# A change to a kernel

A Trainium2 kernel in raw Bass. Each change is traced through the code before it is run; then its result is given, and at the end why.

## The inputs

From the reference program:

~~~python
D_MODEL = 1024
BATCH = 1
SEQ = 512
DEPTH = 2
GRID_W = 64
CTX_LEN = 256
N_MIXERS = 3
RW_HEAD = 64
RW_HEADS = D_MODEL // RW_HEAD
RW_DECAY_LORA = 64
RW_AAA_LORA = 64
RW_GATE_LORA = 128
AT_HEAD = 128
AT_Q_HEADS = D_MODEL // AT_HEAD
AT_KV_HEADS = 2
Q_BLOCK = 128
ROPE_BASE = 10000.0
NA_HEAD = 64
NA_HEADS = D_MODEL // NA_HEAD
WIN_H = 8
WIN_W = 16
D_FF = -(-8 * D_MODEL // (3 * 256)) * 256
N_RWKV = len(range(0, DEPTH, N_MIXERS))
N_GQA = len(range(1, DEPTH, N_MIXERS))
N_NA = len(range(2, DEPTH, N_MIXERS))
RMS_EPS = 1e-6
LNX_EPS = 64e-5
NORM_EPS = 1e-12
kernel_name = "hybrid_rwkv7_gqa_natten_prefix_dit"
~~~

The reference program's inputs, by name, type and shape:

~~~text
x: float32 [1, 512, 1024]
c: float32 [1, 1024]
ctx: float32 [1, 256, 1024]
c_ctx: float32 [1024]
mod_w: float32 [2, 1024, 6144]
mod_b: float32 [2, 6144]
norm_mix: float32 [2, 1024]
norm_ffn: float32 [2, 1024]
ff_w1: float32 [2, 1024, 2816]
ff_w3: float32 [2, 1024, 2816]
ff_w2: float32 [2, 2816, 1024]
rw_mu: float32 [1, 6, 1024]
rw_wr: float32 [1, 1024, 1024]
rw_wk: float32 [1, 1024, 1024]
rw_wv: float32 [1, 1024, 1024]
rw_wo: float32 [1, 1024, 1024]
rw_w0: float32 [1, 2, 1024]
rw_w1: float32 [1, 2, 1024, 64]
rw_w2: float32 [1, 2, 64, 1024]
rw_a0: float32 [1, 2, 1024]
rw_a1: float32 [1, 2, 1024, 64]
rw_a2: float32 [1, 2, 64, 1024]
rw_g1: float32 [1, 1024, 128]
rw_g2: float32 [1, 128, 1024]
rw_kk: float32 [1, 1024]
rw_ka: float32 [1, 1024]
rw_rk: float32 [1, 16, 64]
rw_lnx_g: float32 [1, 1024]
rw_lnx_b: float32 [1, 1024]
at_wq: float32 [1, 1024, 1024]
at_wk: float32 [1, 1024, 256]
at_wv: float32 [1, 1024, 256]
at_wo: float32 [1, 1024, 1024]
at_gq: float32 [1, 128]
at_gk: float32 [1, 128]
na_wqkv: float32 [0, 1024, 3072]
na_wo: float32 [0, 1024, 1024]
na_gq: float32 [0, 64]
na_gk: float32 [0, 64]
na_rpb: float32 [0, 16, 15, 31]
~~~

## The kernel

This version passes the check below. Parts that the changes do not touch are left out, as marked.

~~~python
from contextlib import ExitStack
import numpy as np
import concourse.bass as bass
from concourse import mybir
F32 = mybir.dt.float32
F32R = mybir.dt.float32r
ALU = mybir.AluOpType
ACT = mybir.ActivationFunctionType
AX = mybir.AxisListType.X
P = 128
D = 1024
CT = D // P
CTX, LAT = 256, 512
TOK = CTX + LAT
SEGS = ((0, CTX), (CTX, LAT))
# ... lines 16 to 34 left out
    def __init__(self, eng, sem):
        self.eng, self.sem, self.off, self.n, self.outer = eng, sem, 0, 0, []
# ... lines 37 to 47 left out
def signal(eng, ins, sem, value):
    ins.then_inc(sem, 1)
    eng.wait_ge(sem, value)
# ... lines 51 to 61 left out
class Core:
    def __init__(self, nc, ctx):
        self.nc, self.ctx, self.count = nc, ctx, 0
    def sb(self, name, shape):
        return self.ctx.enter_context(self.nc.sbuf_tensor(name, shape, F32))
    def sem(self, name):
        return self.ctx.enter_context(self.nc.semaphore(name))
# ... lines 69 to 71 left out
class Modulation:
    def __init__(self, c, ctx, d, name, deep):
        sb = lambda n, s: ctx.enter_context(c.nc.sbuf_tensor(f"{name}_{n}", s, F32))
        sem = lambda n: ctx.enter_context(c.nc.semaphore(f"{name}_{n}"))
        self.c, self.nc, self.deep = c, c.nc, deep
        self.raw = [sb(f"raw{s}", [P, 4, MOD_W]) for s in range(deep)]
        self.row = sb("row", [P, MOD_W])
        self.loaded = [sem(f"loaded{s}") for s in range(deep)]
        self.product, self.copied, self.turned, self.stored = (sem(n) for n in ("product", "row_copied", "turned", "stored"))
        self.src = d["mod_w"].rearrange("l (k p) e -> l p k e", p=P)
        self.first = 0
# ... lines 83 to 87 left out
        l, at = n // (MOD_BLOCKS // 2), n % (MOD_BLOCKS // 2) * MOD_W
# ... lines 89 to 109 left out
    def copy(self, act, n):
        m = n - self.first
        act.wait_ge(self.product, 2 * m + 2)
        need(act, self.turned, m)
        self.nc.scalar.copy(self.row[:], self.bank(m)[:, 0:MOD_W]).then_inc(self.copied, 1)
    def store(self, dve, n):
        m, c = n - self.first, self.c
        dve.wait_ge(self.turned, m + 1)
        mod = c.mod[:].rearrange("p l m r -> p (l m) r")
# ... lines 119 to 121 left out
    def gain(self, dve, l, kind, base, r):
# ... lines 123 to 125 left out
def opening(c, d, a, spilled):
    nc = c.nc
    T = TOK // P
    with ExitStack() as ctx:
        sb = lambda n, s: ctx.enter_context(nc.sbuf_tensor(n, s, F32))
        sem = lambda n: ctx.enter_context(nc.semaphore(n))
        rows = [sb(f"par_rows{n}", [P, P]) for n in range(3)]
        xt, xs, h = sb("xt", [P, T, D]), sb("x_scaled", [P, T, D]), sb("x_channels", [P, CT, TOK])
        squares, std = sb("x_squares", [P, T]), sb("x_std", [P, T])
# ... lines 135 to 139 left out
        squared, rooted, inverted, scaled = (sem(n) for n in ("x_squared", "x_rooted", "x_inverted", "x_was_scaled"))
# ... lines 141 to 161 left out
        with nc.Block() as block:
# ... lines 163 to 233 left out
            def _(dve):
# ... lines 235 to 267 left out
                for r in range(2):
                    mods.gain(v, 0, 0, PNM, r).then_inc(gains, 1)
                dve.wait_ge(gains, 2)
                for k in range(CT):
                    dve.wait_ge(s_turned, k + 1)
                    v.tensor_scalar(a[:, k, CTX + 2:TOK + 2], scaled_bank(k)[1][:, 0:LAT], c.gain[:, 0, 0, 0, k:k + 1],
                                    c.mod[:, 0, k, 0:1], ALU.mult, ALU.add).then_inc(a_lat, 1)
# ... lines 275 to 277 left out
            def _(act):
# ... lines 279 to 282 left out
                for t in range(T):
                    if t in (0, 2):
                        act.wait_ge(x_loaded[t // 2], 16)
                    nc.scalar.activation(xs[:, t, :], xt[:, t, :], ACT.Square, accum_out=squares[:, t:t + 1]).then_inc(squared, 1)
                act.wait_ge(squared, T)
                nc.scalar.activation(std[:], squares[:], ACT.Sqrt, scale=1.0 / D, bias=c.eps[:, 0:1]).then_inc(rooted, 1)
# ... lines 289 to 291 left out
                for k in range(CT):
                    act.wait_ge(s_turned, k + 1)
                    nc.scalar.activation(a[:, k, 1:CTX + 1], scaled_bank(k)[0][:, 0:CTX], ACT.Identity,
                                         scale=c.gain[:, 0, 0, 1, k:k + 1], bias=c.mod[:, 0, k, 1:2]).then_inc(a_ctx, 1)
# ... lines 296 to 361 stand in the diff
        self.nc = c.nc
        self.raw, self.hi, self.lo = sb("raw", F32), sb("hi", F32R), sb("lo", F32R)
        self.loaded, (self.rounded, self.rest, self.product) = c.weight_sems[0:2], c.weight_sems[2:5]
        self.at, self.loads = c.weight_units, c.weight_loads
        c.weight_units, c.weight_loads = c.weight_units + units, [c.weight_loads[s] + loads[s] for s in range(2)]
# ... lines 367 to 376 left out
    def subtract(self, eng, n, s, k_tiles):
        eng.wait_ge(self.rounded, self.at + n + 1)
# ... lines 379 to 381 left out
def three_passes(pe, out, w, x, first, last):
    pe.matmul(out, w[0], x[0], start=first, stop=False)
    pe.matmul(out, w[0], x[1], start=False, stop=False)
    return pe.matmul(out, w[1], x[0], start=False, stop=last)
def rwkv_inputs(c, d, a, xx, hidden, full, dram):
    nc = c.nc
    with ExitStack() as ctx:
        sb = lambda n, s, dt=F32: ctx.enter_context(nc.sbuf_tensor(n, s, dt))
        sem = lambda n: ctx.enter_context(nc.semaphore(n))
        w = SplitWeights(c, ctx, "proj", CT, 3 * (CT + 1), (15, 14))
        mods = Modulation(c, ctx, d, "mod1", 3)
        mods.first = MOD_EARLY
# ... lines 394 to 406 left out
        AHEAD = 6
        def mods_after(u):
            counts = [4 if n % (CT + 1) == CT else 1 for n in range(UNITS - 1)] + [0]
            first = MOD_EARLY + AHEAD + sum(counts[:u])
            return list(range(first, min(first + counts[u], MOD_BLOCKS)))
        class Unit:
            def __init__(self, first, i=0):
                if isinstance(i, int):
                    first, i = first + 2 * i, 0
                self.i, self.n, self.s = i, first + 2 * i, first % 2
                self.loads = first // 2 + i + (1 if first >= (CT, 2 * CT + 1)[self.s] else 0)
                self.first = first
# ... lines 419 to 460 left out
        with nc.Block() as block:
# ... lines 462 to 501 left out
            def _(pe):
                class Pe(Part):
                    eng = pe
                    def product(self, u, q, tile):
# ... lines 506 to 513 left out
                        first = static and tile in (0, CT)
# ... lines 515 to 523 left out
                    def mod(self, n):
# ... lines 525 to 530 left out
            def _(dve):
                v = nc.vector
                class Dve(Part):
                    eng = dve
                    def shift(self, k):
                        v.tensor_tensor(xx[:, k, :], a[:, k, 0:PAD], a[:, k, 2:PAD + 2], ALU.add).then_inc(shifted, 1)
                        dve.wait_ge(shifted, 2 * k + 1)
                        v.scalar_tensor_tensor(xx[:, k, :], xx[:, k, :], 0.5, a[:, k, 1:PAD + 1], ALU.mult, ALU.subtract)\
                            .then_inc(shifted, 1)
                        dve.wait_ge(shifted, 2 * k + 2)
                    def mod(self, n):
# ... lines 542 to 593 left out
            def _(pool):
                class Pool(Part):
                    eng = pool
                    def mix(self, q, k, s):
                        m = CT * q + k
                        pool.wait_ge(mix_rounded, m + 1)
                        signal(pool, nc.gpsimd.tensor_tensor(column(mix_lo[q % 2], k), full[s][:],
                                                             column(mix_hi[q % 2], k).bitcast(F32), ALU.subtract), mix_rest, m + 1)
                schedule(Pool())
# ... lines 603 to 606 left out
    def __init__(self, g):
        self.g, self.t, self.j = g, g // PER_PAIR, g % PER_PAIR
        self.third, self.parity, self.pair = g % 3, g % 2, self.t % 2
        self.lowest = (GROUP * self.j, (0, 8, 4)[self.j])
# ... lines 611 to 615 left out
    def __init__(self):
        self.total, self.number, self.key = {}, {}, {}
# ... lines 618 to 623 left out
def recurrence(c, d, dram, hidden, full):
    nc = c.nc
    with ExitStack() as ctx:
        sb = lambda n, s: ctx.enter_context(nc.sbuf_tensor(n, s, F32))
        sem = lambda n: ctx.enter_context(nc.semaphore(n))
# ... lines 629 to 642 left out
        ident, centre = sb("ident_heads", [P, CH]), sb("centre_heads", [P, CH])
# ... lines 644 to 656 left out
        tables, masks_loaded, stored = sem("head_tables"), sem("masks_loaded"), sem("pair_stored")
# ... lines 658 to 671 left out
        before = lambda e: ep[0][:, :, 0:CH] if e == 0 else ep[1][:, :, 1:]
        through = lambda e: ep[0][:, :, 1:] if e == 0 else ep[1][:, :, 0:CH]
# ... lines 674 to 971 left out
        with nc.Block() as block:
# ... lines 973 to 1201 left out
                    def spread(self, bank, norm):
                        for i in range(TOK // P):
                            for h in range(2):
                                mm = pe.matmul(tokens_of(bank)[half(h), i * P:(i + 1) * P],
                                               norm[:, 2 * i + h:2 * i + h + 1].to_broadcast([P, CH]), c.ident[:],
                                               start=True, stop=True)
                        return mm
# ... lines 1209 to 1246 left out
            def _(dve):
                v = nc.vector
                class Dve(Part):
# ... lines 1250 to 1285 left out
                    def feature(self, t, name):
# ... lines 1287 to 1339 left out
                        elif name == "gated":
                            after(dve, use, t, "gate", "y_bonus")
                            need(dve, stored, 16 * t)
                            ins = v.tensor_tensor(gated[:], y_sb[:], tokens_of(work(use, "side", t, "gate")), ALU.mult)
# ... lines 1344 to 1356 left out
            def _(act):
                a = nc.scalar
                class Act(Part):
# ... lines 1360 to 1386 left out
                    def feature(self, t, name):
# ... lines 1388 to 1397 left out
                        elif name in ("sigmoid0", "sigmoid1", "sigmoid2", "sigmoid3"):
# ... lines 1399 to 1405 left out
                            ins = a.activation(dst[:], tokens_of(work(use, "side", t, name.replace("sigmoid", "map"))), ACT.Sigmoid,
                                               bias=col((PW0, PW0 + CT, PA0, PA0 + CT)[m], t))
# ... lines 1408 to 1428 left out
                        elif name == "y_root":
                            after(act, use, t, "y_sum")
                            ins = a.activation(norm_y[:], work(use, "side", t, "y_sum")[:, 0:2 * (TOK // P)], ACT.Sqrt,
                                               scale=1.0 / CH, bias=c.eps[:, 1:2])
# ... lines 1433 to 1436 left out
            def _(pool):
                g = nc.gpsimd
                class Pool(Part):
                    def diag(self, G):
# ... lines 1441 to 1444 left out
                        for e in range(2):
                            at = G.lowest[e]
                            ins = g.tensor_tensor(diag[G.parity][:, e], ident[:].unsqueeze(1).to_broadcast([P, GROUP, CH]),
# ... lines 1448 to 1463 left out
                    def feature(self, t, name):
# ... lines 1465 to 1467 left out
                        if name in ("b_gate0", "b_gate1"):
                            e = int(name[6])
                            after(pool, use, t, f"key_gate{e}", "kk_scale")
                            ins = g.tensor_tensor(b_in[s][e][:], b_in[s][e][:], kk[:], ALU.mult)
                        elif name in ("k_gate0", "k_gate1"):
                            e = int(name[6])
                            after(pool, use, t, f"key_gate{e}")
                            ins = g.tensor_tensor(k_in[s][e][:], k_in[s][e][:], k_s[s][:], ALU.mult)
                        elif name == "k_sum":
                            after(pool, use, t, "k_gate0", "k_gate1", "kk_sum")
                            ins = g.tensor_tensor(tmp[:], k_in[s][0][:], k_in[s][1][:], ALU.add)
                        elif name in ("r_decay0", "r_decay1"):
# ... lines 1480 to 1484 left out
                            ins = g.tensor_tensor(ar[s][e][:, :, 1, :], chunks(r_s[s]), through(e), ALU.mult)
# ... lines 1486 to 1488 left out
                                g.tensor_copy(ends[s][:, 0, :], ep[0][:, :, CH:CH + 1].rearrange("p n o -> p (n o)"))
                                ins = g.tensor_copy(ends[s][:, 1, :], ep[1][:, :, 0:1].rearrange("p n o -> p (n o)"))
                        ins.then_inc(features["pool"], 1)
# ... lines 1492 to 1498 stand in the diff
    with ExitStack() as ctx:
        w = SplitWeights(c, ctx, name, CT, CT, (CT // 2, CT // 2))
        added = ctx.enter_context(nc.semaphore(f"{name}_added"))
        if from_dram:
            x_hi, x_lo, h_loaded = (ctx.enter_context(nc.semaphore(f"{name}_{n}")) for n in (
                "rhs_rounded", "rhs_rest", "residual_loaded"))
            x_loaded = [ctx.enter_context(nc.semaphore(f"{name}_rhs_loaded{n}")) for n in range(2)]
            whole = ctx.enter_context(nc.sbuf_tensor(f"{name}_rhs", [P, CT, TOK], F32))
        view = weight.rearrange("(k p) e -> p k e", p=P)
        with nc.Block() as block:
            @block.sync
            def _(sp):
                def pair(i):
                    for s in range(2):
                        cols = slice(s * P, s * P + P) if isinstance(i, int) else bass.ds((2 * i + s) * P, P)
                        w.load(sp, 2 * i + s, s, view[:, :, cols])
                        if from_dram and isinstance(i, int):
                            part = slice(4 * s, 4 * s + 4)
                            sp.dma_start(whole[:, part, :], from_dram[0][:, part, :]).then_inc(x_loaded[s], 16)
                    if from_dram and isinstance(i, int):
                        sp.dma_start(h[:], from_dram[1]).then_inc(h_loaded, 16)
                by_two(sp, 0, CT // 2, pair)
            @block.tensor
            def _(pe):
                def pair(i):
                    for s in range(2):
                        n = 2 * i + s
                        pe.wait_ge(w.rest, w.at + n + 1)
# ... lines 1527 to 1534 left out
                        mm.then_inc(w.product, 1)
                by_two(pe, 0, CT // 2, pair)
            @block.scalar
            def _(act):
                def pair(i):
                    for s in range(2):
                        w.round(act, 2 * i + s, s, i, CT)
                        if from_dram and isinstance(i, int):
# ... lines 1543 to 1549 stand in the diff
                    dve.wait_ge(w.product, w.at + m + 1)
                    for q, (at, width) in enumerate(segs):
                        r = 1 if at == 0 else 0
                        gate = c.mod[:, layer, :, r][:, bass.ds(gate_row + m, 1)]
# ... lines 1554 to 1567 left out
                    pair(0)
                    dve.wait_ge(h_loaded, 16)
                    by_two(dve, 1, CT // 2, pair)
                else:
# ... lines 1572 to 1578 stand in the diff
    HT = FT // 2
    UP, UNITS = 2 * HT, 2 * HT + CT
    at0 = segs[0][0]
    with ExitStack() as ctx:
# ... lines 1583 to 1589 stand in the diff
            "activated", "multiplied", "g_rounded", "g_rest", "added"))
        up = [d[n][layer].rearrange("(k p) e -> p k e", p=P) for n in ("ff_w1", "ff_w3")]
        down = d["ff_w2"][layer].rearrange("(k p) e -> p k e", p=P)
        def halves(eng, tile, outputs):
# ... lines 1594 to 1601 left out
        with nc.Block() as block:
            @block.sync
            def _(sp):
                def tile(half, m, parity):
                    col = (half * HT + m) * P
                    cols = slice(col, col + P) if isinstance(m, int) else bass.ds(col, P)
                    for s in range(2):
                        w.load(sp, UNITS * half + 2 * m + s, s, up[s][:, :, cols])
                def outputs(half, j):
                    for s in range(2):
                        col = (2 * j + s) * P
                        cols = slice(col, col + P) if isinstance(j, int) else bass.ds(col, P)
                        w.load(sp, UNITS * half + UP + 2 * j + s, s, down[:, half * HT:(half + 1) * HT, cols])
# ... lines 1615 to 1626 stand in the diff
                                                  (hi[:, k, at:at + width], lo[:, k, at:at + width]),
                                                  k == 0, k == CT - 1)
                        mm.then_inc(w.product, 1)
                def outputs(half, j):
                    for s in range(2):
                        pe.wait_ge(w.rest, w.at + UNITS * half + UP + 2 * j + s + 1)
                        if not isinstance(j, int):
                            pe.wait_ge(added, ns * (CT * half + 2 * j + s - 1))
                        for k in range(HT):
# ... lines 1636 to 1639 left out
                            for q, (at, width) in enumerate(segs):
                                g = slice(at - at0, at - at0 + width)
                                mm = three_passes(pe, c.bank[4 + 2 * s + q][:, 0:width],
                                                  (w.hi[s][:, k, :], w.lo[s][:, k, :]),
# ... lines 1644 to 1649 stand in the diff
                def finish(half, m, parity, s):
                    t = HT * half + m
                    if s == 0:
                        act.wait_ge(w.product, w.at + UNITS * half + 2 * m + 1)
# ... lines 1654 to 1657 left out
                    else:
                        act.wait_ge(multiplied, t + 1)
                        at = bass.ds(m, 1) if not isinstance(m, int) else slice(m, m + 1)
                        signal(act, nc.scalar.copy(g_hi[:, at, :].rearrange("p o t -> p (o t)"), prod[:]),
                               g_rounded, t + 1)
                def tile(half, m, parity):
                    for s in range(2):
# ... lines 1665 to 1679 stand in the diff
                    t = HT * half + m
                    dve.wait_ge(w.product, w.at + UNITS * half + 2 * m + 2)
                    dve.wait_ge(activated, t + 1)
                    for q, (at, width) in enumerate(segs):
                        g = slice(at - at0, at - at0 + width)
                        ins = nc.vector.tensor_tensor(prod[:, g], c.bank[4 * parity + 2 + q][:, 0:width], silu[:, g], ALU.mult)
# ... lines 1686 to 1691 left out
                def add(half, m, s):
                    dve.wait_ge(w.product, w.at + UNITS * half + UP + m + 1)
                    for q, (at, width) in enumerate(segs):
                        r = 1 if at == 0 else 0
                        gate = c.mod[:, layer, :, r][:, bass.ds(40 + m, 1)]
                        signal(dve, nc.vector.scalar_tensor_tensor(
                            h[:, m, at:at + width], c.bank[4 + 2 * s + q][:, 0:width], gate, h[:, m, at:at + width],
                            ALU.mult, ALU.add), added, ns * (CT * half + m) + q + 1)
                def tile(half, m, parity):
                    for s in range(2):
                        w.subtract(dve, UNITS * half + 2 * m + s, s, CT)
# ... lines 1703 to 1710 stand in the diff
                    for s in range(2):
                        w.subtract(dve, UNITS * half + UP + 2 * j + s, s, HT)
                        if not isinstance(j, int):
# ... lines 1714 to 1723 stand in the diff
    with ExitStack() as ctx:
# ... lines 1725 to 1738 stand in the diff
        wk = d["at_wk"][0].rearrange("(k p) e -> p k e", p=P)
        wq = d["at_wq"][0].rearrange("(k p) e -> p k e", p=P)
        def segs_of(n):
            return SEGS if isinstance(n, int) and n < KV_HEADS else SEGS[1:]
        def steps(eng, step, order=None):
# ... lines 1744 to 1753 left out
        with nc.Block() as block:
            @block.sync
            def _(sp):
                sp.dma_start(wv[:], d["at_wv"][0].rearrange("(k p) e -> p k e", p=P)).then_inc(v_loaded, 16)
                for s in range(2):
                    w.load(sp, s, s, wk[:, :, s * P:(s + 1) * P])
                for t, s in ((cos, "k_cos"), (sin, "k_sin"), (swap, "k_swap")):
                    sp.dma_start(t[:], d[s]).then_inc(tables, 16)
                with sp.Fori(0, HEADS // 2) as i:
                    for s in range(2):
                        w.load(sp, 2 * i + s + KV_HEADS, s, wq[:, :, bass.ds((2 * i + s) * P, P)])
# ... lines 1765 to 1782 stand in the diff
                        pe.wait_ge(w.rest, w.at + n + 1)
                        need(pe, copied, n - 1)
                        for kt in range(CT):
# ... lines 1786 to 1789 left out
                        mm.then_inc(w.product, 1)
                    if there(n - 1):
                        pe.wait_ge(squared, n)
# ... lines 1793 to 1796 left out
                        mm.then_inc(summed, 1)
                    if there(n - 2):
                        if isinstance(n, int) and n == KV_HEADS:
                            pe.wait_ge(tables, 48)
                        pe.wait_ge(normed, n - 1)
                        need(pe, rotated, n - 2)
                        for b in range(2):
                            mm = pe.matmul(c.bank[4][half(b), 0:LAT], swap[half(b), half(b)], raw[s][half(b), CTX:TOK],
                                           start=True, stop=True)
                        mm.then_inc(swapped, 1)
# ... lines 1807 to 1820 stand in the diff
                    if there(n - 1):
                        act.wait_ge(summed, n)
                        need(act, normed, n - 1)
                        for at, width in segs_of(n - 1):
                            ins = nc.scalar.activation(std[:, at:at + width], c.bank[5 + (at > 0)][:, 0:width], ACT.Sqrt,
                                                       scale=1.0 / P, bias=c.eps[:, 0:1])
                        ins.then_inc(rooted, 1)
                    if there(n):
                        act.wait_ge(w.product, w.at + n + 1)
                        need(act, rotated, n - 1)
                        need(act, summed, n - 1)
                        for at, width in segs_of(n):
                            ins = nc.scalar.copy(raw[s][:, at:at + width], c.bank[2 * s + (at > 0)][:, 0:width])
                        signal(act, ins, copied, n + 1)
                        at = segs_of(n)[0][0]
                        nc.scalar.activation(sq[s][:, at:], raw[s][:, at:], ACT.Square).then_inc(squared, 1)
# ... lines 1837 to 1844 stand in the diff
                        w.subtract(pool, n + 1, 1 - s, CT)
                steps(pool, step)
            @block.vector
            def _(dve):
                order = Order(dve, order_sem)
                v_ = nc.vector
                def step(n, s, i=None):
# ... lines 1852 to 1865 left out
                    if there(n - 1):
                        at = segs_of(n - 1)[0][0]
                        gain = PGK if at == 0 else PGQ
                        dve.wait_ge(rooted, n)
                        order(v_.reciprocal(std[:, at:], std[:, at:]))
# ... lines 1871 to 1877 stand in the diff
    QT = LAT // P
    T = TOK // P
    HALF = TOK // 2
# ... lines 1881 to 1883 left out
    with ExitStack() as ctx:
        sb = lambda n, s: ctx.enter_context(nc.sbuf_tensor(n, s, F32))
        sem = lambda n: ctx.enter_context(nc.semaphore(n))
# ... lines 1887 to 1889 left out
        scored, maxed, expd, scaled, turned, copied, out_ready, out_rounded, out_rest, order = (
# ... lines 1891 to 1896 left out
        with nc.Block() as block:
# ... lines 1898 to 1938 left out
            def _(act):
# ... lines 1940 to 1944 left out
                def copy(n):
                    h, at = n // QT, n % QT * P
                    act.wait_ge(turned, n + 1)
                    need(act, out_ready, h - 1)
                    signal(act, nc.scalar.copy(pt[h % 2][:, :, at:at + P].rearrange("p (b s) t -> p b s t", b=2),
                                               c.banks[:, 4:6, 0:HALF].rearrange("p b (s t) -> p b s t", t=P)), copied, n + 1)
# ... lines 1951 to 1964 left out
            def _(dve):
                step = Order(dve, order)
                v_ = nc.vector
# ... lines 1968 to 1972 left out
                def scale(n):
                    s = n % 3
                    dve.wait_ge(expd, n + 1)
                    step(v_.reciprocal(rec[:, s:s + 1], den[:, s:s + 1]))
                    signal(dve, v_.tensor_scalar(prob[s][:], prob[s][:], rec[:, s:s + 1], None, ALU.mult), scaled, n + 1)
                def rest(h):
# ... lines 1979 to 1990 left out
def store(c, h, out):
    nc = c.nc
    T = LAT // P
    with ExitStack() as ctx:
        y = ctx.enter_context(nc.sbuf_tensor("y_rows", [P, T, D], F32))
        turned, copied, stored = (ctx.enter_context(nc.semaphore(n)) for n in ("out_turned", "out_turned_copied", "stored"))
        rows = out[0].rearrange("(t p) e -> t p e", p=P)
        with nc.Block() as block:
            @block.tensor
            def _(pe):
                for t in range(T):
                    for q in range(2):
                        n = 2 * t + q
                        if n >= 4:
                            pe.wait_ge(copied, n - 3)
                        for k in range(4):
                            mm = pe.transpose(c.bank[n % 4][:, k * P:(k + 1) * P],
                                              h[:, 4 * q + k, CTX + t * P:CTX + (t + 1) * P], c.ident[:])
                        mm.then_inc(turned, 1)
            @block.vector
            def _(dve):
                for n in range(2 * T):
                    dve.wait_ge(turned, n + 1)
                    nc.vector.tensor_copy(y[:, n // 2, 512 * (n % 2):512 * (n % 2) + 512], c.bank[n % 4][:])\
                        .then_inc(copied, 1)
            @block.sync
            def _(sp):
                for t in range(T):
                    sp.wait_ge(copied, 2 * t + 2)
                    sp.dma_start(rows[t], y[:, t, :]).then_inc(stored, 16)
                sp.wait_ge(stored, 16 * T)
def backbone(nc, d, out):
    with ExitStack() as ctx:
        c = Core(nc, ctx)
        c.banks = ctx.enter_context(nc.psum_tensor("banks", [P, 8, 512], F32))
        c.bank = [c.banks[:, n, :] for n in range(8)]
        c.pair = [c.banks[:, n:n + 2, :].rearrange("p b s -> p (b s)") for n in (4, 6)]
        c.ident, c.ones_head, c.ones = c.sb("ident", [P, P]), c.sb("ones_head", [P, P]), c.sb("ones", [P, P])
        c.fold = c.sb("fold", [P, 2])
        c.par, c.mod, c.gain = c.sb("par", [P, NPAR]), c.sb("mod", [P, 2, 48, 2]), c.sb("gain", [P, 2, 2, 2, CT])
        c.cond, c.eps = c.sb("cond", [P, CT, 32]), c.sb("eps", [P, 2])
        rkv_dram = [nc.dram_tensor(n, [P, CT, TOK], F32, kind="Internal").ap() for n in ("r_all", "k_all", "v_all", "mixed_all")]
# ... lines 2033 to 2041 stand in the diff
        with nc.sbuf_tensor("hidden", [P, 3, TOK], F32) as hidden, nc.sbuf_tensor("mix_full0", [P, PAD], F32) as full0, \
                nc.sbuf_tensor("mix_full1", [P, PAD], F32) as full1:
            full = (full0, full1)
            with nc.sbuf_tensor("shifted", [P, CT, PAD], F32) as xx, nc.sbuf_tensor("normed", [P, CT, PAD + 2], F32) as a:
                opening(c, d, a, spill)
# ... lines 2047 to 2061 stand in the diff
        "rw_ka", "rw_rk", "rw_lnx_g", "rw_lnx_b", "at_wq", "at_wk", "at_wv", "at_wo", "at_gq", "at_gk"]
def shape_tables():
    f = np.float32
    i, j = np.indices((P, P))
# ... lines 2066 to 2103 left out
~~~

## The check

Each version is built for the chip and then run in the instruction-level simulator with its race detector on. The run must end, and the outputs must be finite and agree with the reference within bounds. A version can fail by a data race, a semaphore race, a deadlock, NaN or inf, wrong values, a read of memory that it has not written, or a refusal by the build. The simulator fills memory that was never written with NaN and refuses most reads of bytes that still belong to an earlier tile.

## Change 1, to the kernel above

~~~diff
--- before.py
+++ after.py
@@ -296,66 +296,83 @@
                 for n in (8, 9):
                     mods.copy(act, n)
 class Norm:
-    def __init__(self, c, ctx, name, h, layer, kind, hi, lo, segs):
-        sb = lambda n, s: ctx.enter_context(c.nc.sbuf_tensor(f"{name}_{n}", s, F32))
-        self.c, self.h, self.layer, self.kind, self.hi, self.lo, self.segs = c, h, layer, kind, hi, lo, segs
-        self.std, self.scaled = sb("std", [P, TOK]), sb("scaled", [P, 2, TOK])
-        self.full = sb("full", [P, 2, TOK])
-        (self.squared, self.summed, self.rooted, self.inverted, self.normed, self.written, self.rounded,
+    LATENT, CONTEXT = 4, 5
+    def __init__(self, c, h, layer, kind, hi, lo, segs):
+        self.c, self.nc, self.h, self.layer, self.kind, self.hi, self.lo, self.segs = c, c.nc, h, layer, kind, hi, lo, segs
+        self.at0 = segs[0][0]
+        self.blocks = range(self.at0 // P, TOK // P)
+        self.x, self.pool_sum, self.rows = c.norm_x, c.norm_acc, c.norm_rows
+        (self.squared, self.pooled, self.summed, self.rooted, self.inverted, self.spread_done, self.normed, self.rounded,
          self.rest) = c.norm_sems
-        self.tiles, self.before = CT * c.norms, c.norm_segs
-        c.norms, c.norm_segs = c.norms + 1, c.norm_segs + len(segs)
-        self.number = c.norms
-        self.at0 = segs[0][0]
-        self.banks = {CTX: c.bank[6], 0: c.bank[7]}
+        self.number, self.steps = c.norms, c.norm_steps
+        self.tiles = CT * self.number
+        c.norms, c.norm_steps = c.norms + 1, c.norm_steps + CT * len(segs)
+    def clear(self, pool):
+        self.nc.gpsimd.memset(self.pool_sum[:], 0.0).then_inc(self.pooled, 1)
+    def square(self, act, m, s):
+        act.wait_ge(self.pooled, 7 * self.number + 1 + m)
+        act.activation(self.x[:, s:s + 1, self.at0:], self.h[:, bass.ds(m, 1), self.at0:], ACT.Square).then_inc(self.squared, 1)
+    def accumulate(self, pool, m, s):
+        pool.wait_ge(self.squared, self.tiles + 1 + m)
+        pool.wait_ge(self.pooled, 7 * self.number + 1 + m)
+        pool.tensor_tensor(self.pool_sum[:, self.at0:], self.pool_sum[:, self.at0:], self.x[:, s, self.at0:], ALU.add)\
+            .then_inc(self.pooled, 1)
+    def table(self, act):
+        act.activation(self.rows[:, CT - 1:CT], self.c.eps[:, 0:1], ACT.Sqrt)
+    def last_squares(self, act):
+        for b in range(2):
+            act.activation(self.x[:, b, self.at0:], self.h[:, CT - 2 + b, self.at0:], ACT.Square).then_inc(self.squared, 1)
+    def sums(self, pe):
+        c = self.c
+        pe.wait_ge(self.pooled, 7 * (self.number + 1))
+        for n, i in enumerate(self.blocks):
+            pe.matmul(c.bank[n][:, 0:1], self.pool_sum[:, i * P:(i + 1) * P], c.ones[:, 0:1], start=True, stop=False)
+        for b in range(2):
+            pe.wait_ge(self.squared, self.tiles + CT - 1 + b)
+            for n, i in enumerate(self.blocks):
+                mm = pe.matmul(c.bank[n][:, 0:1], self.x[:, b, i * P:(i + 1) * P], c.ones[:, 0:1], start=False, stop=(b == 1))
+        mm.then_inc(self.summed, 1)
+    def root(self, act):
+        n = len(self.blocks)
+        act.wait_ge(self.summed, self.number + 1)
+        act.activation(self.rows[:, 0:n], self.c.banks[:, 0:n, 0], ACT.Sqrt, scale=1.0 / D, bias=self.c.eps[:, 0:1])\
+            .then_inc(self.rooted, 1)
+    def invert(self, dve):
+        n = len(self.blocks)
+        dve.wait_ge(self.rooted, self.number + 1)
+        dve.reciprocal(self.rows[:, 0:n], self.rows[:, 0:n]).then_inc(self.inverted, 1)
+    def spread(self, pe):
+        pe.wait_ge(self.inverted, self.number + 1)
+        for n, i in enumerate(self.blocks):
+            out = self.spread_of(0 if i < CTX // P else CTX)
+            at = i * P if i < CTX // P else i * P - CTX
+            mm = pe.matmul(out[:, at:at + P], self.rows[:, n:n + 1].to_broadcast([P, P]), self.c.ident[:], start=True, stop=True)
+        mm.then_inc(self.spread_done, 1)
+    def spread_of(self, at):
+        return self.c.bank[self.CONTEXT if at == 0 else self.LATENT]
+    def scale(self, dve, k):
+        dve.wait_ge(self.spread_done, self.number + 1)
+        if k >= 3:
+            dve.wait_ge(self.rest, self.steps + len(self.segs) * (k - 2))
+        for at, n in self.segs:
+            r = 1 if at == 0 else 0
+            dve.scalar_tensor_tensor(self.x[:, k % 3, at:at + n], self.h[:, k, at:at + n],
+                                     self.c.gain[:, self.layer, self.kind, r, k:k + 1], self.spread_of(at)[:, 0:n],
+                                     ALU.mult, ALU.mult).then_inc(self.normed, 1)
+    def shift(self, k, at):
+        return self.c.mod[:, self.layer, 24 * self.kind + k, (1 if at == 0 else 0):(2 if at == 0 else 1)]
+    def high(self, act, k):
+        for q, (at, n) in enumerate(self.segs):
+            act.wait_ge(self.normed, self.steps + len(self.segs) * k + q + 1)
+            act.activation(self.hi[:, k, at:at + n], self.x[:, k % 3, at:at + n], ACT.Identity, bias=self.shift(k, at))\
+                .then_inc(self.rounded, 1)
+    def low(self, dve, k):
+        for q, (at, n) in enumerate(self.segs):
+            dve.wait_ge(self.rounded, self.steps + len(self.segs) * k + q + 1)
+            dve.scalar_tensor_tensor(self.lo[:, k, at:at + n], self.x[:, k % 3, at:at + n], self.shift(k, at),
+                                     self.hi[:, k, at:at + n].bitcast(F32), ALU.add, ALU.subtract).then_inc(self.rest, 1)
     def ready(self, pe, k):
-        pe.wait_ge(self.rest, self.tiles + k + 1)
-    def sums(self, pe):
-        for k in range(CT):
-            pe.wait_ge(self.squared, self.tiles + k + 1)
-            for at, n in self.segs:
-                mm = pe.matmul(self.banks[at][:, 0:n], self.c.ones[:], self.full[:, k % 2, at:at + n],
-                               start=(k == 0), stop=(k == CT - 1))
-            mm.then_inc(self.summed, 1)
-    def squares(self, act):
-        for k in range(CT):
-            if k >= 2:
-                act.wait_ge(self.summed, self.tiles + k - 1)
-            signal(act, act.activation(self.full[:, k % 2, self.at0:], self.h[:, k, self.at0:], ACT.Square),
-                   self.squared, self.tiles + k + 1)
-    def write(self, act):
-        c, ns, at0 = self.c, len(self.segs), self.at0
-        act.wait_ge(self.summed, self.tiles + CT)
-        for at, n in self.segs:
-            act.activation(self.std[:, at:at + n], self.banks[at][:, 0:n], ACT.Sqrt, scale=1.0 / D,
-                           bias=c.eps[:, 0:1]).then_inc(self.rooted, 1)
-        for k in range(CT):
-            act.wait_ge(self.normed, self.tiles + k + 1)
-            if k >= 2:
-                act.wait_ge(self.rest, self.tiles + k - 1)
-            for at, n in self.segs:
-                r = 1 if at == 0 else 0
-                act.activation(self.full[:, k % 2, at:at + n], self.scaled[:, k % 2, at:at + n], ACT.Identity,
-                               scale=c.gain[:, self.layer, self.kind, r, k:k + 1],
-                               bias=c.mod[:, self.layer, 24 * self.kind + k, r:r + 1]).then_inc(self.written, 1)
-            act.wait_ge(self.written, CT * self.before + ns * (k + 1))
-            act.copy(self.hi[:, k, at0:TOK], self.full[:, k % 2, at0:]).then_inc(self.rounded, 1)
-    def scale(self, dve):
-        ns, at0 = len(self.segs), self.at0
-        def scale(k):
-            if k >= 2:
-                dve.wait_ge(self.written, CT * self.before + ns * (k - 1))
-            dve.tensor_tensor(self.scaled[:, k % 2, at0:], self.h[:, k, at0:], self.std[:, at0:], ALU.mult)\
-                .then_inc(self.normed, 1)
-        dve.wait_ge(self.rooted, self.before + ns)
-        signal(dve, dve.reciprocal(self.std[:, at0:], self.std[:, at0:]), self.inverted, self.number)
-        scale(0)
-        for k in range(CT):
-            if k + 1 < CT:
-                scale(k + 1)
-            dve.wait_ge(self.rounded, self.tiles + k + 1)
-            dve.tensor_tensor(self.lo[:, k, at0:TOK], self.full[:, k % 2, at0:], self.hi[:, k, at0:TOK].bitcast(F32),
-                              ALU.subtract).then_inc(self.rest, 1)
+        pe.wait_ge(self.rest, self.steps + len(self.segs) * (k + 1))
 class SplitWeights:
     def __init__(self, c, ctx, name, k_tiles, units, loads):
         sb = lambda n, dt: [ctx.enter_context(c.nc.sbuf_tensor(f"{name}_{n}{s}", [P, k_tiles, P], dt)) for s in range(2)]
@@ -1492,7 +1509,7 @@
                 pool.wait_ge(tables, 6)
                 pool.wait_ge(masks_loaded, 64)
                 schedule(Pool())
-def dense(c, name, weight, hi, lo, segs, h, layer, gate_row, from_dram=None):
+def dense(c, name, weight, hi, lo, segs, h, layer, gate_row, norm, from_dram=None):
     nc = c.nc
     ns = len(segs)
     at0 = segs[0][0]
@@ -1543,7 +1560,17 @@
                             act.wait_ge(x_loaded[s], 16)
                             for k in range(4 * s, 4 * s + 4):
                                 signal(act, nc.scalar.copy(hi[:, k, at0:TOK], whole[:, k, at0:TOK]), x_hi, k + 1)
+                        if not isinstance(i, int):
+                            act.wait_ge(added, ns * (2 * i + s - 1))
+                            norm.square(act, 2 * i + s - 2, s)
                 by_two(act, 0, CT // 2, pair)
+                norm.table(act)
+            @block.gpsimd
+            def _(pool):
+                norm.clear(pool)
+                with pool.Fori(1, CT // 2) as i:
+                    for s in range(2):
+                        norm.accumulate(pool, 2 * i + s - 2, s)
             @block.vector
             def _(dve):
                 def add(m, s):
@@ -1572,7 +1599,7 @@
                     by_two(dve, 0, CT // 2, pair)
                 add(CT - 2, 0)
                 add(CT - 1, 1)
-def feed_forward(c, d, h, hi, lo, layer, segs):
+def feed_forward(c, d, h, hi, lo, layer, segs, norm, following=None):
     nc = c.nc
     name = f"ffn{layer}"
     ns = len(segs)
@@ -1583,7 +1610,6 @@
         sb = lambda n, s: ctx.enter_context(nc.sbuf_tensor(f"{name}_{n}", s, F32))
         sem = lambda n: ctx.enter_context(nc.semaphore(f"{name}_{n}"))
         w = SplitWeights(c, ctx, name, HT, 2 * UNITS, (UNITS, UNITS))
-        norm = Norm(c, ctx, f"norm_{name}", h, layer, 1, hi, lo, segs)
         g_hi, g_lo = (ctx.enter_context(nc.sbuf_tensor(f"{name}_{n}", [P, HT, TOK - at0], F32R)) for n in ("g_hi", "g_lo"))
         silu, prod = sb("silu", [P, TOK - at0]), sb("gated", [P, TOK - at0])
         activated, multiplied, g_rounded, g_rest, added = (sem(n) for n in (
@@ -1615,12 +1641,23 @@
                 halves(sp, tile, outputs)
             @block.tensor
             def _(pe):
+                def first_tile():
+                    for k in range(CT):
+                        norm.ready(pe, k)
+                        for s in range(2):
+                            if k == 0:
+                                pe.wait_ge(w.rest, w.at + s + 1)
+                            for q, (at, width) in enumerate(segs):
+                                mm = three_passes(pe, c.bank[2 * s + q][:, 0:width], (w.hi[s][:, k, :], w.lo[s][:, k, :]),
+                                                  (hi[:, k, at:at + width], lo[:, k, at:at + width]), k == 0, k == CT - 1)
+                            if k == CT - 1:
+                                mm.then_inc(w.product, 1)
                 def tile(half, m, parity):
+                    if isinstance(m, int) and half == 0:
+                        return first_tile()
                     for s in range(2):
                         pe.wait_ge(w.rest, w.at + UNITS * half + 2 * m + s + 1)
                         for k in range(CT):
-                            if isinstance(m, int) and half == s == 0:
-                                norm.ready(pe, k)
                             for q, (at, width) in enumerate(segs):
                                 mm = three_passes(pe, c.bank[4 * parity + 2 * s + q][:, 0:width],
                                                   (w.hi[s][:, k, :], w.lo[s][:, k, :]),
@@ -1644,6 +1681,7 @@
                                                   (g_hi[:, k, g], g_lo[:, k, g]), k == 0, k == HT - 1)
                         mm.then_inc(w.product, 1)
                 norm.sums(pe)
+                norm.spread(pe)
                 halves(pe, tile, outputs)
             @block.scalar
             def _(act):
@@ -1665,15 +1703,31 @@
                         w.round(act, UNITS * half + 2 * m + s, s, UNITS // 2 * half + m, CT)
                         if not isinstance(m, int):
                             finish(half, m - 1, 1 - parity, s)
-                        elif half == 0 and s == 1:
-                            norm.write(act)
+                        elif half == 0 and s == 0:
+                            norm.high(act, 0)
+                        elif half == 0:
+                            for k in range(1, CT):
+                                norm.high(act, k)
                 def outputs(half, j):
                     for s in range(2):
                         w.round(act, UNITS * half + UP + 2 * j + s, s, UNITS // 2 * half + HT + j, HT)
                         if isinstance(j, int):
                             finish(half, HT - 1, 0, s)
-                norm.squares(act)
+                        elif half and following:
+                            act.wait_ge(added, ns * (CT + 2 * j + s - 1))
+                            following.square(act, 2 * j + s - 2, s)
+                norm.last_squares(act)
+                norm.root(act)
                 halves(act, tile, outputs)
+                if following:
+                    following.table(act)
+            @block.gpsimd
+            def _(pool):
+                if following:
+                    following.clear(pool)
+                    with pool.Fori(1, CT // 2) as j:
+                        for s in range(2):
+                            following.accumulate(pool, 2 * j + s - 2, s)
             @block.vector
             def _(dve):
                 def multiply(half, m, parity):
@@ -1703,8 +1757,13 @@
                         if isinstance(m, int):
                             if half:
                                 add(0, CT - 2 + s, s)
-                            elif s == 1:
-                                norm.scale(dve)
+                            elif s == 0:
+                                norm.scale(dve, 1)
+                            else:
+                                for k in range(CT):
+                                    if k + 2 < CT:
+                                        norm.scale(dve, k + 2)
+                                    norm.low(dve, k)
                         elif s == 1:
                             multiply(half, m - 1, 1 - parity)
                 def outputs(half, j):
@@ -1714,10 +1773,12 @@
                             add(half, 2 * j - 2 + s, s)
                         elif s == 1:
                             multiply(half, HT - 1, 0)
+                norm.invert(dve)
+                norm.scale(dve, 0)
                 halves(dve, tile, outputs)
                 for s in range(2):
                     add(1, CT - 2 + s, s)
-def qkv(c, d, h, hi, lo, q, k, v):
+def qkv(c, d, h, hi, lo, q, k, v, norm):
     nc = c.nc
     NH = KV_HEADS + HEADS
     KVD = KV_HEADS * P
@@ -1725,14 +1786,16 @@
         sb = lambda n, s: ctx.enter_context(nc.sbuf_tensor(n, s, F32))
         sem = lambda n: ctx.enter_context(nc.semaphore(n))
         w = SplitWeights(c, ctx, "qk_w", CT, NH, (NH // 2, NH // 2))
-        norm = Norm(c, ctx, "norm1", h, 1, 0, hi, lo, SEGS)
+        V_BANKS = (0, 1, 2, 3, 6, 7)
         wv = sb("wv", [P, CT, KVD])
         wv_hi, wv_lo = (ctx.enter_context(nc.sbuf_tensor(n, [P, CT, KVD], F32R)) for n in ("wv_hi", "wv_lo"))
         cos, sin, swap = sb("cos", [P, LAT]), sb("sin", [P, LAT]), sb("swap", [P, P])
         raw = [sb(f"qk_raw{s}", [P, TOK]) for s in range(2)]
         sq = [sb(f"qk_sq{s}", [P, TOK]) for s in range(2)]
         std, turned = sb("qk_std", [P, TOK]), sb("qk_turned", [P, LAT])
-        tables, v_loaded, v_rounded, v_rest = sem("rope_loaded"), sem("wv_loaded"), sem("wv_rounded"), sem("wv_rest")
+        first, second = slice(0, CT // 2), slice(CT // 2, CT)
+        tables, v_loaded, v_rounded = sem("rope_loaded"), sem("wv_loaded"), sem("wv_rounded")
+        v_rest = [sem(f"wv_rest{n}") for n in range(2)]
         v_product, v_copied = sem("v_product"), sem("v_copied")
         copied, squared, summed, rooted, normed, swapped, rotated, order_sem = (sem(n) for n in (
             "qk_copied", "qk_squared", "qk_summed", "qk_rooted", "qk_normed", "qk_swapped", "qk_rotated", "qk_dve_order"))
@@ -1765,18 +1828,17 @@
             @block.tensor
             def _(pe):
                 norm.sums(pe)
-                pe.wait_ge(v_rest, 1)
-                for t in range(TOK // P):
-                    if t >= 2:
-                        pe.wait_ge(v_copied, t - 1)
-                    at = slice(t * P, (t + 1) * P)
-                    for kt in range(CT):
-                        if t == 0:
-                            norm.ready(pe, kt)
-                        mm = three_passes(pe, c.bank[6 + t % 2][:, 0:KVD],
-                                          (hi[:, kt, at], lo[:, kt, at]),
+                norm.spread(pe)
+                for kt in range(CT):
+                    norm.ready(pe, kt)
+                    if kt % (CT // 2) == 0:
+                        pe.wait_ge(v_rest[kt // (CT // 2)], 1)
+                    for t in range(TOK // P):
+                        at = slice(t * P, t * P + P)
+                        mm = three_passes(pe, c.bank[V_BANKS[t]][:, 0:KVD], (hi[:, kt, at], lo[:, kt, at]),
                                           (wv_hi[:, kt, :], wv_lo[:, kt, :]), kt == 0, kt == CT - 1)
-                    mm.then_inc(v_product, 1)
+                        if kt == CT - 1:
+                            mm.then_inc(v_product, 1)
                 pe.wait_ge(v_copied, TOK // P)
                 def step(n, s, i=None):
                     if there(n):
@@ -1807,14 +1869,17 @@
                 steps(pe, step)
             @block.scalar
             def _(act):
-                norm.squares(act)
+                norm.last_squares(act)
+                norm.root(act)
                 act.wait_ge(v_loaded, 16)
-                nc.scalar.copy(wv_hi[:], wv[:]).then_inc(v_rounded, 1)
+                for part in (first, second):
+                    nc.scalar.copy(wv_hi[:, part, :], wv[:, part, :]).then_inc(v_rounded, 1)
+                for k_tile in range(CT):
+                    norm.high(act, k_tile)
                 w.round(act, 0, 0, 0, CT)
-                norm.write(act)
                 for t in range(TOK // P):
                     act.wait_ge(v_product, t + 1)
-                    signal(act, nc.scalar.copy(v[:, t, :], c.bank[6 + t % 2][:, 0:KVD]), v_copied, t + 1)
+                    signal(act, nc.scalar.copy(v[:, t, :], c.bank[V_BANKS[t]][:, 0:KVD]), v_copied, t + 1)
                 def step(n, s, i=None):
                     if not isinstance(n, int) or n + 1 < NH:
                         w.round(act, n + 1, 1 - s, pair_of(n, s, i), CT)
@@ -1837,8 +1902,9 @@
                 steps(act, step)
             @block.gpsimd
             def _(pool):
-                pool.wait_ge(v_rounded, 1)
-                signal(pool, nc.gpsimd.tensor_tensor(wv_lo[:], wv[:], wv_hi[:].bitcast(F32), ALU.subtract), v_rest, 1)
+                pool.wait_ge(v_rounded, 2)
+                nc.gpsimd.tensor_tensor(wv_lo[:, second, :], wv[:, second, :], wv_hi[:, second, :].bitcast(F32), ALU.subtract)\
+                    .then_inc(v_rest[1], 1)
                 w.subtract(pool, 0, 0, CT)
                 def step(n, s, i=None):
                     if not isinstance(n, int) or n + 1 < NH:
@@ -1871,7 +1937,16 @@
                         x = raw[1 - s]
                         signal(dve, v_.scalar_tensor_tensor(x[:, at:], x[:, at:], c.par[:, gain:gain + 1], std[:, at:],
                                                             ALU.mult, ALU.mult), normed, n)
-                norm.scale(dve)
+                norm.invert(dve)
+                norm.scale(dve, 0)
+                dve.wait_ge(v_rounded, 1)
+                v_.tensor_tensor(wv_lo[:, first, :], wv[:, first, :], wv_hi[:, first, :].bitcast(F32), ALU.subtract)\
+                    .then_inc(v_rest[0], 1)
+                norm.scale(dve, 1)
+                for k_tile in range(CT):
+                    if k_tile + 2 < CT:
+                        norm.scale(dve, k_tile + 2)
+                    norm.low(dve, k_tile)
                 steps(dve, step, order)
 def attend(c, q, k, v, o_hi, o_lo):
     nc = c.nc
@@ -2033,9 +2108,9 @@
         spill = nc.dram_tensor("residual", [P, CT, TOK], F32, kind="Internal").ap()
         both, latent = SEGS, SEGS[1:]
         c.spilled, c.first_loaded = c.sem("tokens_spilled"), c.sem("first_pair_loaded")
-        c.norms, c.norm_segs = 0, 0
+        c.norms, c.norm_steps = 0, 0
         c.norm_sems = [c.sem(f"norm_{n}") for n in (
-            "squared", "summed", "rooted", "inverted", "normed", "written", "rounded", "rest")]
+            "squared", "pooled", "summed", "rooted", "inverted", "spread", "normed", "rounded", "rest")]
         c.weight_sems = [c.sem(f"weights_{n}") for n in ("loaded0", "loaded1", "rounded", "rest", "product")]
         c.weight_units, c.weight_loads = 0, [0, 0]
         wide = lambda n, dt=F32: nc.sbuf_tensor(n, [P, CT, TOK], dt)
@@ -2047,15 +2122,17 @@
                 rwkv_inputs(c, d, a, xx, hidden, full, rkv_dram)
             recurrence(c, d, rkv_dram, hidden, full)
         h = c.sb("residual_stream", [P, CT, TOK])
+        c.norm_x, c.norm_acc, c.norm_rows = c.sb("norm_x", [P, 3, TOK]), c.sb("norm_squares", [P, TOK]), c.sb("norm_rows", [P, CT])
         with wide("operand_hi", F32R) as hi, wide("operand_lo", F32R) as lo:
-            dense(c, "rwkv_out", d["rw_wo"][0], hi, lo, both, h, 0, 16, from_dram=(rkv_dram[3], spill))
-            feed_forward(c, d, h, hi, lo, 0, both)
+            norms = [Norm(c, h, layer, kind, hi, lo, segs) for layer, kind, segs in ((0, 1, both), (1, 0, both), (1, 1, latent))]
+            dense(c, "rwkv_out", d["rw_wo"][0], hi, lo, both, h, 0, 16, norms[0], from_dram=(rkv_dram[3], spill))
+            feed_forward(c, d, h, hi, lo, 0, both, norms[0], norms[1])
             with nc.sbuf_tensor("q_heads", [P, HEADS, LAT], F32) as q, nc.sbuf_tensor("k_heads", [P, KV_HEADS, TOK], F32) as k, \
                     nc.sbuf_tensor("v_rows", [P, TOK // P, KV_HEADS * P], F32) as v:
-                qkv(c, d, h, hi, lo, q, k, v)
+                qkv(c, d, h, hi, lo, q, k, v, norms[1])
                 attend(c, q, k, v, hi[:, :, CTX:TOK], lo[:, :, CTX:TOK])
-            dense(c, "att_out", d["at_wo"][0], hi, lo, latent, h, 1, 16)
-            feed_forward(c, d, h, hi, lo, 1, latent)
+            dense(c, "att_out", d["at_wo"][0], hi, lo, latent, h, 1, 16, norms[2])
+            feed_forward(c, d, h, hi, lo, 1, latent, norms[2])
         store(c, h, out)
 _INS = ["x", "c", "ctx", "c_ctx", "mod_w", "mod_b", "norm_mix", "norm_ffn", "ff_w1", "ff_w3", "ff_w2", "rw_mu", "rw_wr",
         "rw_wk", "rw_wv", "rw_wo", "rw_w0", "rw_w1", "rw_w2", "rw_a0", "rw_a1", "rw_a2", "rw_g1", "rw_g2", "rw_kk",
~~~

### Trace

1. Hunks in order.
- `Norm`: local tiles go; shared `c.norm_x` [P,3,TOK], `c.norm_acc` [P,TOK], `c.norm_rows` [P,CT] replace them. New or rewritten methods include `clear`, `square`, `accumulate`, `table`, `last_squares`, `sums`, `root`, `invert`, `spread`, `scale`, `high`, `low`. Sums use banks 0..5, spreads banks 4 and 5.
- `dense`: takes `norm`; ACT squares tiles 0..5; Pool clears and accumulates.
- `feed_forward`: takes `norm`, `following`; PE `first_tile` on banks 0..3; ACT, DVE and a new Pool block.
- `qkv`: `V_BANKS`, `wv` split in halves, `v_rest` a pair of semaphores.
- `backbone`: nine norm semaphores, three shared tiles, three `Norm` objects numbered 0, 1, 2.

2. `pooled` counts. Norm N adds 1 in `clear` and 6 in `accumulate` (i = 1..3, s = 0,1, so m = 0..5), 7 in all. `square` waits for `7 * self.number + 1 + m`: norm 0 waits for 1, 2, ..., 6. At m = 2 the wait for 3 means clear, m = 0 and m = 1 are complete, so slot 0 is free. `sums` waits for 7, 14, 21. `squared` gets 6 + 2 = 8 per norm, matching `self.tiles = CT * self.number`; PE waits for 7 and 8 for the last two. The counts hold.

3. Is h final when squared in `dense`? `act.wait_ge(added, ns * (2 * i + s - 1))`, tile m = 2i+s-2. DVE leaves `added` at ns*(m+1) after that tile, the same number. At i = 3, s = 1, tile 5 is squared after 6*ns. ACT issues `w.round` for unit 2i+s before this wait, so the weights that later products need are not held up. In the ffn, `ns * (CT + 2 * j + s - 1)` equals ns*(8+m+1), the end of the half-1 add. Closed. Tiles 6 and 7 are squared in the next block, as the old `squares` also read them across that boundary.

4. Sums and root. `pe.matmul(c.bank[n][:, 0:1], self.pool_sum[...], c.ones[:, 0:1], start=True, stop=False)` opens one group per bank, n = 0..5 (0..3 for latent). The groups sit in different 2 KiB banks, so no start clears another's bits. `root` reads `c.banks[:, 0:n, 0]` as [P,n] after `summed`. The output rows are tokens and `spread` multiplies a broadcast column by the identity, giving out[m,j] = rows[j]. Block 2 goes to bank 4 at column 0, block 5 to column 384. The repeated starts in bank 4 clear bits, not data, as the Trainium skill's PSUM page states. Spread waits for `inverted`, which follows root's reads of banks 4 and 5.

5. Ring of three `x` slots. `scale(0)` writes slot 0, which held the square of tile 6; it waits for `spread_done`, which follows `summed`. `scale(3)` waits for rest of steps + ns*1, so `low(0)` has read slot 0, and that `low` followed `high(0)` through `rounded`. `scale(7)` waits for steps + ns*5, met by `low(4)`, issued before it. No cycle: ACT runs round 0, high 0, round 1, high 1..7; DVE runs invert, scale 0, subtract 0, scale 1, subtract 1, then scale 2, low 0 and so on. Each wait names something already issuable.

6. PSUM overlap of spreads and tiles. `first_tile` writes 2s+q, banks 0..3, after `ready(0)`, so after root. The following odd-parity tile writes banks 4..7; it comes after `ready(7)`, and `low(7)` follows every `scale` read. In `qkv`, `V_BANKS` leaves 4 and 5 alone while scales still read them. Closed.

7. Operands. `low` computes (x + shift) - hi, with a [P,1] scalar and hi viewed as F32; `high` gives x + shift rounded to F32R. `scale` has one PSUM tensor input, allowed for VectorE. Pool touches only SBUF. `qkv`'s first half of `wv_lo` is made by DVE after `v_rounded` 1, the second by Pool after 2; PE waits for `v_rest[0]` at kt = 0 and `v_rest[1]` at kt = 4.

8. Who else uses `norm_acc` inside one block? All three objects take `self.pool_sum = c.norm_acc`. `feed_forward(c, d, h, hi, lo, 0, both, norms[0], norms[1])` runs both objects in one `nc.Block()`. On PE the block begins with `norm.sums(pe)` for norm 0:
   - `pe.wait_ge(self.pooled, 7 * (self.number + 1))`, a wait for 7, already met by `dense`;
   - six matmuls, each with `self.pool_sum[:, i * P:(i + 1) * P]` as stationary operand.
   On Pool the same block begins with `following.clear(pool)` for norm 1: `self.nc.gpsimd.memset(self.pool_sum[:], 0.0).then_inc(self.pooled, 1)`.
   What makes the memset wait for the six reads? `clear` has no `wait_ge`, and the Pool body has nothing before it. PE's increment `summed` is awaited only by ACT's `root`.

9. Could a later Pool wait save it? The first `accumulate` waits for `squared` 9 and `pooled` 8, but both follow the memset in program order; they protect the adds, not the clear. Could the block entry order it? The block boundary puts both after `dense`, not one before the other. Could PE's wait put the reads first? It is a wait for at least 7, still true once the clear has made it 8. So a Pool write of all 768 columns and a PE read of the same bytes are unordered. The overview page of the Trainium skill says engines run in parallel and synchronize only through semaphores, and no semaphore joins these two.

10. Other uses of `clear`. In `dense` rwkv_out no sums precede it. In `dense` att_out, norm 2 clears in a block of its own, after `qkv`'s sums. In ffn1 `following` is None. Only the ffn0 block is at fault. The other shared tiles there: norm 1's `square` writes `norm_x` late, after `added` reached values that descend from products made after all of norm 0's rests; `following.table` writes column 7 of `norm_rows`, never read. Both close.

11. Space: the old per-norm tiles took 15,360 bytes in ffn and qkv; the new ones take 9,216 + 3,072 + 32 = 12,320, so those peaks shrink. `attend` carries them newly; its total cannot be formed, because its tiles are left out.

12. Weighing. The unordered pair of steps 8 and 9 exists on every schedule, and a race detector should meet it at the start of the first feed-forward. If the memset lands first, the sum of squares for tiles 0..5 is lost and values go wrong, but the race itself is reported first. Nothing else found stops the build or an earlier block. The forecast is a data race on `norm_acc`, Pool's memset against PE's matmul reads.

Verdict before the run: it fails with a data race (chance of passing: 4 in 100).

### Result

The version failed with a data race.

~~~text
RaceCondition: Single-core race (core 0)
READ(norm_squares) without proper synchronization with prior op WRITE(norm_squares) which is Pool instruction #325, but this READ is only synchronized with Pool instructions through #324.
Prior Instruction I-20881 :  PL Memset out=[dt.float32@norm_squares_set:[[768, 128], [1, 768]]] mode=Const constant=0  update:S[norm_pooled]++1
Current Instruction I-19253 :  PE Matmult wait:S[norm_pooled]>=7 out=[dt.float32@banks_set:[[4096, 128], [1, 1]]] in=[dt.float32@ones_set:[[128, 128], [1, 1]], dt.float32@norm_squares_set:[[768, 128], [1, 128]]] start_tensor_calc=True stop_tensor_calc=False tile_size=(128, 128) tile_position=(0, 0) 
~~~

## Trying a fix

Step 8 found this fault: Pool #325, the `norm_squares` memset of norm 1's `clear`, is unordered with norm 0's PE Matmult, whose wait is only `norm_pooled` >= 7. The clear must wait until the previous norm's `sums` has finished; `summed` counts one per norm.

~~~diff
--- before.py
+++ after.py
@@ -309,4 +309,6 @@
         c.norms, c.norm_steps = c.norms + 1, c.norm_steps + CT * len(segs)
     def clear(self, pool):
+        if self.number:
+            pool.wait_ge(self.summed, self.number)
         self.nc.gpsimd.memset(self.pool_sum[:], 0.0).then_inc(self.pooled, 1)
     def square(self, act, m, s):
~~~

Norm 1's clear now waits for `summed` 1, raised by the last matmul of norm 0's `sums`, after all six reads of `norm_squares`. Norm 2 waits for 2, already reached in qkv; norm 0 waits for nothing. PE's sums need the earlier `pooled` count 7 and the `squared` counts of ACT's `last_squares`, which has no wait, so no cycle arises, and neither counts nor space change. The remaining risk is a second fault hidden behind this early stop, in ffn0's later squares, qkv's split or left-out lines. Chance of passing: 80 in 100.

The patched version passed the check.

The pass confirms that ordering `clear` behind the previous norm's `sums` removes the race; the patched version was not run on a chip. The patch is a cure and keeps the whole change. It gives up only the clear's overlap with `sums`, including the matmuls on `self.x` that do not read the accumulator. The same wait could stand before `following.clear(pool)` in `feed_forward`, the one block that needs it.

## Why change 1 failed

The deciding rule is in the overview page of the Trainium skill: engines run in parallel and synchronize only through semaphores. Before the change no two norms shared an SBUF tile that holds squares. Each `Norm` had its own `full` tile, and ACT's `squares` waited for `summed` before it wrote a slot again, so each overwrite followed PE's read of the old square.

A chip would be exposed too: a memset landing first loses the squares of tiles 0 to 5. That outcome is not run.

The trace in hindsight. The forecast was right. Steps 8 and 9 decided it and hold: they named the instruction pair, the tile and the wait of the message, including the point that a count of 8 still meets that wait. Step 10 confined the fault to the first feed-forward. The patched version puts the wait in `clear` itself, where norm 0 skips it and norm 2 finds it already met.

The recount agrees: 7 `pooled` and 8 `squared` increments per norm, waits of 9 and 8 in norm 1's first `accumulate`, and 15,360 against 12,320 bytes.

Step 9's point that the block boundary puts both after `dense` rested on left-out builder behaviour. The pass of the patched version settles, for the simulator only, the doubts closed in steps 2 to 7 and the space total for `attend` that step 11 left open. No second fault showed.

To carry over. When a change lets two successive users of one shared accumulator meet in a single block, check that the next user's clear is ordered after the last read by the previous one, by a wait or by a chain of waits; the reader's own greater-or-equal wait on the accumulator's counter does not by itself order that clear.
